# A change to a kernel

A Trainium2 kernel in raw Bass. Each change is traced through the code before it is run; then its result is given, and at the end why.

## The inputs

From the reference program:

~~~python
D_MODEL = 1024
BATCH = 1
SEQ = 512
DEPTH = 1
DA_HEADS = 8
DA_HEAD_DIM = 64
DA_V_DIM = 2 * DA_HEAD_DIM
DA_QK_W = DA_HEADS * 2 * DA_HEAD_DIM
DA_V_W = DA_HEADS * DA_V_DIM
Q_BLOCK = 128
DIL_PAIRS = ((128, 1), (512, 4), (2048, 16))
DIL_HEADS_PER_GROUP = 4
DIL_HEADS = DIL_HEADS_PER_GROUP * len(DIL_PAIRS)
DIL_HEAD_DIM = 64
DIL_W = DIL_HEADS * DIL_HEAD_DIM
DIL_OUT_W = DIL_HEADS_PER_GROUP * DIL_HEAD_DIM
N_BRANCH = 2
IN_COLS = 2 * DA_QK_W + DA_V_W + 3 * DIL_W + N_BRANCH * D_MODEL
ROPE_THETA = 500000.0
ROT_DIM = 16
D_FF = 2816
EPS = 1e-6
NEG = -1e30
DEPTH_2 = 2
N_EVEN = (DEPTH_2 + 1) // 2
N_ODD = DEPTH_2 // 2
ROPE_THETA_2 = 10000.0
BLOCK = 128
A_HEADS = 8
A_KV_HEADS = 2
A_GROUP = A_HEADS // A_KV_HEADS
A_HEAD_DIM = D_MODEL // 16
A_WINDOW = 128
A_WIDTH = A_HEADS * A_HEAD_DIM
A_KV_WIDTH = A_KV_HEADS * A_HEAD_DIM
B_WIDTH = D_MODEL // 2
POOL_WINDOWS = (2, 4, 8, 16)
B_GROUPS = len(POOL_WINDOWS)
B_GROUP_DIM = B_WIDTH // B_GROUPS
C_HEADS = 8
def setup_inputs(seed=0):
    out = dict(first_inputs(seed))
    for name, value in second_inputs(seed + 1).items():
        if name != "x":
            out[name + "_2"] = value
    return out
def setup_inputs(seed=0):
    import zlib
    import numpy as np
    out = dict(_drawn_inputs(seed))
    spreads = {}
    factors = {'g_post_ffn2': 3.168,
     'e_norm_mix_2': 6.667,
     'e_sink_2': 8.0,
     'e_pool_scale_2': 7.427,
     'o_norm_mix_2': 3.296,
     'o_g_cq_2': 21.602,
     'o_g_ckv_2': 59.238,
     'o_conv_b_2': 51.587,
     'o_lru_ba_2': 200.0,
     'o_lru_bx_2': 200.0,
     'norm_mlp_2': 9.907,
     'final_norm_2': 23.114}
    for name, (base, spread) in spreads.items():
        noise = np.random.default_rng([zlib.crc32(name.encode()), seed]).standard_normal(out[name].shape)
        drawn = base * np.exp(spread * noise) if base else spread * noise
        out[name] = __import__('jax').numpy.asarray(drawn.astype(out[name].dtype))
    for name, factor in factors.items():
        out[name] = (out[name] * factor).astype(out[name].dtype)
    return out
~~~

## The kernel

This version passes the check below. Parts that the changes do not touch are left out, as marked.

~~~python
import concourse.bass as bass
from concourse import mybir
from contextlib import ExitStack
import numpy as np
S = 512
D = 1024
FF1 = 2816
FF2 = 4096
EPS = 1e-6
NEG = -1e30
COLS = ["g_pre_ffn1:8", "g_post_ffn1:8", "g_pre_mix:8", "g_post_mix:8", "g_pre_ffn2:8", "g_post_ffn2:8",
        "g_subln:1", "e_norm:8", "pool_scale:4", "o_norm:8", "g_cq:2", "g_ckv:1", "conv_w:16", "conv_b:4",
        "ba:8", "bx:8", "lam:8", "norm_mlp:16", "final:8", "sink:8", "inv:1", "sign:1", "lamv:4"]
def col_places():
    at, out = 0, {}
# ... lines 16 to 58 left out
    for kind, n in DILATED_ORDER:
# ... lines 60 to 76 left out
    for kind, n in EVEN_ORDER:
# ... lines 78 to 122 left out
        self.i, self.free, self.was = i, (), ()
class Ring:
    def __init__(self, slots, free=()):
        self.slots = [s if isinstance(s, Slot) else Slot(s) for s in slots]
        self.i = 0
        for s in self.slots:
            s.free = free or s.free
    def full(self):
        return all(s.free is None for s in self.slots)
    def take(self):
        n = len(self.slots)
        for _ in range(n):
            s = self.slots[self.i % n]
            self.i += 1
            if s.free is not None:
                s.was, s.free = s.free, None
                return s
        raise AssertionError("every buffer is in use")
class Tile:
    def __init__(self, slot, x, m, k0):
        self.slot, self.bank, self.was, self.x, self.m, self.k0, self.end = slot, slot.i, slot.was, x, m, k0, None
    def freed(self, *events):
        self.slot.free = events
def work_order():
# ... lines 147 to 149 left out
    def put(*a):
        steps.append(a)
    bank = [Slot(i) for i in range(8)]
    G, SB, TB, MB = Ring(bank[0:6]), Ring(bank[2:6]), Ring(bank[6:7]), Ring(bank[7:8])
    T, FT, SSR, SMR = Ring(range(4)), Ring(range(2)), Ring(range(1)), Ring(range(8))
    def share_banks(n):
        G.slots = bank[0:n]
    def out_banks(n):
        SB.slots = bank[2:6] if n == 1 else bank[3:5]
        MB.slots = bank[7:8] if n == 1 else [bank[5], bank[7]]
# ... lines 160 to 226 left out
    class Sum:
# ... lines 228 to 245 left out
        def late(self):
            if self.waiting:
                q, at, tok = self.waiting
# ... lines 249 to 263 left out
        s.slot.free = (("sums", norm),)
# ... lines 265 to 272 left out
        b.free = (("var", norm),)
        b = ring.take()
        put("spread", norm, b.i, b.was, ("sm", q.i))
        q.free = (("spread", norm),)
# ... lines 277 to 280 left out
    def post_norm(s, norm, after, nxt, hfree, natural=False):
# ... lines 282 to 297 left out
        b.free = (("post", (s, 7)),)
# ... lines 299 to 309 left out
        for ks, ns in (((0, 1, 2), range(some)), ((0, 1, 2), range(some, len(keys))), ((3, 4, 5), range(len(keys)))):
# ... lines 311 to 326 left out
        u.free = (("gated", (s, f)),)
        q.free = (("v_lo", (s, f)),)
    def ffn(s, tag, nxt, natural, afree, yfree, extra):
        end = None
        after = [None] * 8
# ... lines 332 to 390 left out
    def fill(n):
        for _ in range(n):
            if filler["gen"] is None:
                return
            try:
                next(filler["gen"])
            except StopIteration:
                filler["gen"] = None
    def ensure(key):
        while key not in done:
            assert filler["gen"] is not None, key
            fill(1)
        return done[key]
    late = []
    def pipeline(units, n1, n2, ahead=False, tp=2, av=3):
        live = [None] * (av + 1)
        owed = 0.0
        units = list(units)
        def advance(u):
            if u is not None:
                next(u, None)
        for u in units + [None] * av:
            live = [u] + live[:av]
            if ahead:
                advance(live[1])
            advance(live[0])
            owed += n1
            fill(int(owed))
            owed -= int(owed)
            if not ahead:
                advance(live[1])
            advance(live[av])
            for l in list(late):
                try:
                    next(l)
                except StopIteration:
                    late.remove(l)
            advance(live[tp])
            owed += n2
            fill(int(owed))
            owed -= int(owed)
            advance(live[tp])
        for l in late:
            for _ in l:
                pass
        late.clear()
    def turn(stage, u, slot, nb, dst, after):
        for c in range(0, nb, 4):
            m = min(4, nb - c)
            tb = TB.take()
            put("turn", stage, u, c, m, slot.i, tb.i, dst.i, after, tb.was, dst.was)
            tb.free = (("turned", (stage, u, c)),)
            if c + m == nb:
                slot.free = (("turn", (stage, u, c)),)
            yield
# ... lines 446 to 462 left out
    EB = Ring(range(6), guard)
# ... lines 464 to 483 left out
    def rope(kind, key, t, after, pool=True):
# ... lines 485 to 487 left out
        r.free = s.free = ((name, key),)
# ... lines 489 to 495 left out
        q.tok = rope(("qk", q.i), key, t, q.was)
# ... lines 497 to 503 left out
            yield from qk_tile(("qd", 2 * g, 0))
            yield from qk_tile(("kd", 2 * g, 0))
# ... lines 506 to 509 left out
    def diff_unit(h, i):
        u = (h, i)
        qs, ks = ensure(("qa", h, 0)), ensure(("ka", h, 0))
        es, r = [EB.take(), EB.take()], SMR.take()
        bs = [SB.take(), SB.take()]
# ... lines 515 to 522 left out
        r.free = es[1].free = (("soft", ("diff", u)),)
        yield
        et = T.take()
        yield from turn("diff", u, es[0], 4, et, (("soft", ("diff", u)),))
        yield
        if i == 0:
            heads[h] = MB.take()
        out = heads[h]
        put("diff_out", u, et.i, out.i, out.was)
        et.free = (("out", ("diff", u)),)
        if i == 3:
            late.append(subln(h, out))
    def subln(h, out):
        o = T.take()
        put("subln_in", h, out.i, o.i, o.was)
        out.free = (("sub_in", h),)
        s = Sum(("sub", h))
        s.add(("tmps", o.i), ("sub_in", h))
        yield
        norm = ("sub", h)
        b, q = G.take(), SMR.take()
# ... lines 544 to 546 left out
        b.free = (("var", norm),)
        yield
        b = G.take()
        put("spread", norm, b.i, b.was, ("sm", q.i))
        q.free = (("spread", norm),)
        put("subln_out", h, b.i, o.i)
        b.free = (("sub_scaled", h),)
        o.free = (("oa_lo", h),)
    pipeline((diff_unit(h, i) for h in range(8) for i in range(4)), 1, 1, av=4)
# ... lines 556 to 562 stand in the diff
        t = yield from feat([("ga", n, 0)], ("h", 1))
        put("gate_a", n, t.bank, where, (t.end, *free))
        t.freed(("ga_scaled", n))
        t = yield from feat([("pa", n, 0)], ("oa",))
        put("gate_pa", n, t.bank, where, (t.end,))
        t.freed(("pa_gated", n))
        yield
    early = [("mg", 0), ("mg", 1), ("ya", 6), ("ya", 7)]
    def stream_dil():
        for kind, n in DILATED_ORDER:
            if kind == "d":
                yield from qk_tile(("qd", n, 0))
                yield from qk_tile(("kd", n, 0))
            else:
                yield from gated_a(n, early[n], va_free)
# ... lines 578 to 615 stand in the diff
        else:
            s1 = T.take()
            where = ("tmps", s1.i)
            run(gated_a(n, where, s1.was))
        t = run(feat([("gb", n, 0)], ("h", 1)))
        s2 = T.take()
        put("gate_b", n, t.bank, s2.i, (t.end, *s2.was))
        t.freed(("gb_scaled", n))
        t = run(feat([("pb", n, 0)], ("od",)))
        put("merge", n, t.bank, s2.i, where, (t.end,), a_end)
        t.freed(("pb_gated", n))
        s2.free = (("merged", n),)
# ... lines 628 to 631 left out
    after = []
    for n in range(8):
        t = run(feat([("wo", n, 0)], ("mg",)))
        put("wo_out", n, t.bank, (t.end, *a_end))
# ... lines 636 to 642 left out
    ET2, EB2 = Ring(range(2), guard), Ring(range(3), guard)
    put("even_in", guard)
    def window_means():
        for kind, g in EVEN_ORDER[2:]:
# ... lines 647 to 688 left out
    v.free = (("ev_turn", 0),)
    tb.free = (("ve", 3),)
    eouts = {}
    def even_unit(n, c, i):
# ... lines 693 to 696 left out
        es, r, b = EB2.take(), SMR.take(), SB.take()
        put("even_score", u, es.i, r.i, b.i, (tq, done[("e", 4)], *b.was), es.was, r.was)
        b.free = (("masked", ("even", u)),)
        yield
        put("soft", ("even", u), ("eb2", es.i), w, r.i)
        r.free = (("soft", ("even", u)),)
        yield
        et = ET2.take()
# ... lines 705 to 710 left out
        et.free = (("out", ("even", u)),)
# ... lines 712 to 714 left out
    pipeline((even_unit(n, c, i) for n in range(4) for c in range(2) for i in range(4)), 0.8, 0)
# ... lines 716 to 763 left out
    LT = Ring(range(9), (("softplus", 0), *guard))
    def latent(which, ts):
        norm = ("lat", which)
        s, qs = Sum(norm, LT), []
# ... lines 768 to 778 left out
        b.free = (("var", norm),)
# ... lines 780 to 782 left out
        r.free = (("spread", norm),)
# ... lines 784 to 788 left out
        b.free = (("lat_out", (which, len(qs) - 1)),)
# ... lines 790 to 853 left out
        xc.free = (("lru_ix", (tl, 1)),)
# ... lines 855 to 868 left out
        h0.free = h1.free = xg.free = (("gelu_out", tl),)
        yield
        put("parts", ("cat", 5, 4 + tl), ("lt", q.i), (("gelu_out", tl),), guard)
        q.free = (("p_lo", ("cat", 5, 4 + tl)),)
# ... lines 873 to 892 left out
        g.free = (("vo", tt),)
    closed.add(c)
    def head(h):
# ... lines 896 to 898 left out
        tok = rope(("oq", q.i), ("oq", h), t, q.was)
        t.freed(("oq_copy", h), ("shuffled", ("oq", h)))
        q.tok = (("oq_copy", h), tok)
# ... lines 902 to 906 left out
        k.tok = (("ok_copy", h), ("kr_copy", 2))
# ... lines 908 to 912 left out
    def odd_unit(h, i):
        u = (h, i)
        qs, ks = ensure(("oq", h)), ensure(("ok", h))
        es, r, b = EB3.take(), SMR.take(), SB.take()
# ... lines 917 to 919 left out
        b.free = (("exp", ("odd", u)),)
        yield
        put("soft", ("odd", u), es.i if isinstance(es.i, tuple) else ("ssb", es.i), S, r.i)
        r.free = (("soft", ("odd", u)),)
        yield
        et = T.take()
# ... lines 926 to 931 left out
        et.free = (("out", ("odd", u)),)
# ... lines 933 to 974 left out
        for _ in old:
            yield
    filler["gen"] = stream_odd()
    pipeline((odd_unit(h, i) for h in range(8) for i in range(4)), 0.9, 0.9, tp=3, av=5)
# ... lines 979 to 991 left out
        self.sem, self.n, self.at = sem, 0, {}
    def up(self, key):
        self.n += 1
        if Mark.counting:
            assert key not in self.at, key
            self.at[key] = self.n
        assert self.at[key] == self.n, key
        return self.sem, 1
# ... lines 1000 to 1006 left out
    def up(self):
        self.n += 1
        return self.sem, 1
# ... lines 1010 to 1013 left out
        self.engine, self.seen = engine, {}
    def wait_ge(self, sem, n):
        if self.seen.get(id(sem), 0) < n:
            self.seen[id(sem)] = n
            self.engine.wait_ge(sem, n)
class Dry:
    def then_inc(self, sem, n):
        return self
    def wait_ge(self, sem, n):
        pass
# ... lines 1024 to 1030 stand in the diff
    F = mybir.ActivationFunctionType
    AX = mybir.AxisListType
    MUL, ADD, SUB, MAX, MIN = A.mult, A.add, A.subtract, A.max, A.min
    places, ncols = col_places()
    plan, steps, open_sums = work_order()
    NR, NW = 2, 4
    SC = 64.0 ** -0.5
    SC3 = 96.0 ** -0.5
    Mark.counting = True
    ctx = ExitStack()
    with ctx:
# ... lines 1042 to 1056 left out
        tmps = sb("tmps", [128, 4, S])
# ... lines 1058 to 1069 left out
        banks = [ctx.enter_context(nc.psum_tensor(f"bank{i}", [128, 512], f32)) for i in range(8)]
# ... lines 1071 to 1081 left out
        with ExitStack() as ph:
            qk = sb("qk", [128, 8, S], where=ph)
            m0 = sb("m0", [128, 4, S], where=ph)
            eb = sb("eb", [128, 3072], where=ph)
            m12 = sb("m12", [128, 256], where=ph)
# ... lines 1087 to 1111 left out
            xrp = sb("xrp", [128, S + 4], where=ph)
            lt = sb("lt", [128, 5, S], where=ph)
            xch = sb("xch", [128, 2, S], f32r, ph)
        qe = xa[:, 0:5, :]
        vo = xa[:, 0:4, :]
        fx = xa[:, 4:8, :]
        spz = [fx[:, 3, 8 * i:8 * i + 8] for i in range(5)]
# ... lines 1119 to 1124 stand in the diff
            kind, i = where[0], where[-1]
            if kind == "x":
                return X(where[1])[:, i, :]
            if kind in ("y", "ya"):
# ... lines 1129 to 1136 stand in the diff
        def C(name, j=0, n=1):
            a = places[name][0] + j
            return cols[:, a:a + n]
        def DC(j, n=1):
            return dcols[:, j:j + n]
        def SM(i, a, n=1):
            return sm[:, 8 * i + a:8 * i + a + n]
# ... lines 1144 to 1149 left out
        def col_of(place):
            return rcs[:, 4 * place[1]:4 * place[1] + 4] if place[0] == "col" else SM(place[1], 4, 4)
        ld = {n: ctx.enter_context(nc.semaphore("s_ld_" + n))
              for n in ("cols", "ident", "pos", "m0", "m12", "c2", "s2", "mw", "icnt", "c3", "s3")}
# ... lines 1154 to 1159 left out
        sums, spread = mark("sums"), mark("spread")
# ... lines 1161 to 1173 left out
        score, masked, maxed, exp, soft = mark("score"), mark("masked"), mark("maxed"), mark("exp"), mark("soft")
        turn, turned, out_mm = mark("turn"), mark("turned"), mark("out")
# ... lines 1176 to 1179 left out
        p_hi, p_lo = mark("p_hi"), mark("p_lo")
# ... lines 1181 to 1193 left out
        chain = Chain(ctx.enter_context(nc.semaphore("s_dve_chain")))
# ... lines 1195 to 1201 left out
        def operand_of(x, k):
# ... lines 1203 to 1212 left out
            key = {"od": ("od", k), "cat": ("cat", x[-1], k), "dl": ("dl", k), "cq": ("cn", k), "ckv": ("cn", 2),
                   "xc": ("xc", x[-1])}[kind]
            return (*parts_of(key), p_hi[key], p_lo[key])
        def parts_of(key):
            kind, k = key[0], key[-1]
            if kind == "od":
# ... lines 1219 to 1227 left out
        for _, _, _, kts, _, w in plan:
            offs.append(place)
            place += 128 * kts * w
        def chunk(c):
            return plan[c][3] * plan[c][5], c % NR, c % NW
        def es_of(stage, i):
            if stage == "odd":
# ... lines 1235 to 1245 stand in the diff
            if kind[0] == "qe":
                return qe[:, kind[1], :], slice(0, 128), SH16, ("tables", 3)
            return (kr if kind[0] == "kr" else qh[:, kind[1], :])[64:96, :], slice(64, 96), SH16, None
        def tmps_add(s, j, q, natural):
            if not natural:
                return xa[:, j, :], xa[:, j, :], tmps[:, q, :]
            return (ya[:, j, :].rearrange("q (p r) -> q r p", r=4), tmps[:, q, :].rearrange("q (r p) -> q r p", r=4),
# ... lines 1253 to 1255 left out
        def sync(sp):
            w = Waits(sp)
            def fetch(c):
                L, i, _ = chunk(c)
                src = t["stream"][offs[c]:offs[c] + 128 * L].rearrange("(p l) -> p l", p=128)
                if c >= NR:
                    w.wait_ge(*lo[c - NR])
                sp.dma_start(wraw[i][:, 0:L], src).then_inc(s_raw[i], 16)
            fetch(0)
            fetch(1)
            for k, *a in steps:
# ... lines 1267 to 1277 left out
                elif k == "mix_masks":
                    for e in a[0]:
                        w.wait_ge(*at(e))
                    sp.dma_start(m0[:, :, :], t["mask0"]).then_inc(ld["m0"], 16)
                    sp.dma_start(m12[:, :], t["mask12"]).then_inc(ld["m12"], 16)
# ... lines 1283 to 1299 left out
        def tensor(pe):
            w = Waits(pe)
            def waits(events):
                for e in events:
                    w.wait_ge(*at(e))
            for k, *a in steps:
                if k == "mm":
# ... lines 1307 to 1309 left out
                    _, _, i = chunk(c)
                    for kk in range(k0, k1):
                        xh, xl, ev_h, ev_l = operand_of(tile.x, k)
                        sh, sl = whi[i][:, kk * cw:kk * cw + cw], wlo[i][:, kk * cw:kk * cw + cw]
                        if plan[c][0][0] == "ukn":
                            sh, sl = whi[i][:, 0:128], wlo[i][:, 0:128]
# ... lines 1316 to 1329 left out
                elif k == "mm1":
                    tile, c, kk, k, last = a
                    out = banks[tile.bank][:, :]
                    _, _, i = chunk(c)
                    xh, xl, ev_h, ev_l = operand_of(tile.x, k)
                    sh, sl = whi[i][:, kk * 128:kk * 128 + 128], wlo[i][:, kk * 128:kk * 128 + 128]
# ... lines 1336 to 1344 left out
                elif k == "tm":
                    tiles, c, k, first, last, cw = a
                    _, _, i = chunk(c)
                    kts = plan[c][3]
                    for kk in range(kts):
                        for tt in range(4):
                            xh, xl, ev_h, ev_l = operand_of(("h", 1), k)
                            xh, xl = xh[:, tt * 128:tt * 128 + 128], xl[:, tt * 128:tt * 128 + 128]
                            sh, sl = whi[i][:, kk * cw:kk * cw + cw], wlo[i][:, kk * cw:kk * cw + cw]
# ... lines 1354 to 1370 left out
                elif k == "sums":
# ... lines 1372 to 1375 left out
                    for i in range(4):
                        for n, (where, tok) in enumerate(terms):
                            waits(tok)
                            p = pe.matmul(banks[b][:, i:i + 1], buf(where)[:, i * 128:i * 128 + 128], ones[:, 0:1],
# ... lines 1380 to 1390 left out
                elif k == "lambda":
# ... lines 1392 to 1394 left out
                    pe.matmul(banks[b][:, 0:2], ones[:, :], SM(7, 0, 2), start=True, stop=True).then_inc(*lam_mm.up(0))
                elif k == "diff_score":
                    u, q, kq, bs, r, es, toks, bwas, rwas, ewas = a
                    sl = slice(u[1] * 128, u[1] * 128 + 128)
                    waits(toks)
                    for c in range(2):
                        rows = slice(64 * c, 64 * c + 64)
                        waits(bwas[c])
# ... lines 1403 to 1419 stand in the diff
                    k0, k1 = max(i - 1, 0), min(i + 2, 4)
                    waits(toks)
                    pe.matmul(banks[b][:, 0:(k1 - k0) * 128], qe[rows, n, sl], qe[rows, 4, k0 * 128:k1 * 128], start=True,
                              stop=True).then_inc(*score.up(("even", (n, c, i))))
                elif k == "odd_score":
                    (h, i), q, kq, b, r, es, toks, rwas, ewas = a
                    waits(toks)
                    pe.matmul(banks[b][:, :], qh[0:96, q, i * 128:i * 128 + 128], kh[0:96, kq, :], start=True,
                              stop=True).then_inc(*score.up(("odd", (h, i))))
                elif k == "turn":
                    stage, u, c, m, es, tb, et, after, was, ewas = a
                    src = es_of(stage, es)
                    waits(after)
                    waits(was)
                    for i in range(m):
                        p = pe.transpose(banks[tb][:, i * 128:i * 128 + 128], src[:, (c + i) * 128:(c + i) * 128 + 128],
                                         ident[:, :])
                    p.then_inc(*turn.up((stage, u, c)))
                elif k == "diff_out":
                    (h, i), et, ob, was = a
                    w.wait_ge(*turned["diff", (h, i), 0])
                    waits((("tm_act", ("va", 1, 3)), ("tm_dve", ("va", 1, 2)), *was))
                    for kt in range(4):
                        p = pe.matmul(banks[ob][:, i * 128:i * 128 + 128], va_v[:, kt, h * 128:h * 128 + 128],
# ... lines 1444 to 1461 stand in the diff
                    k0, k1 = max(i - 1, 0), min(i + 2, 4)
                    w.wait_ge(*turned["even", (n, c, i), 0])
                    w.wait_ge(*ve_m[3])
                    waits(was)
                    for kt in range(k0, k1):
                        p = pe.matmul(banks[ob][rows, sl], ve[:, kt, 64 * c:64 * c + 64],
                                      et2[:, et, (kt - k0) * 128:(kt - k0 + 1) * 128], start=kt == k0, stop=kt == k1 - 1)
                    p.then_inc(*out_mm.up(("even", (n, c, i))))
                elif k == "odd_out":
                    (h, i), et, ob, was = a
                    rows, sl = slice(64 * (h % 2), 64 * (h % 2) + 64), slice(i * 128, i * 128 + 128)
                    w.wait_ge(*turned["odd", (h, i), 0])
                    w.wait_ge(*vo_m[3])
                    waits(was)
                    for kt in range(4):
                        p = pe.matmul(banks[ob][rows, sl], vo[:, kt, h * 64:h * 64 + 64],
                                      tmps[:, et, kt * 128:kt * 128 + 128], start=kt == 0, stop=kt == 3)
                    p.then_inc(*out_mm.up(("odd", (h, i))))
                elif k == "ev_turn":
# ... lines 1481 to 1483 left out
                    for tt in range(4):
                        p = pe.transpose(banks[tb][:, tt * 128:tt * 128 + 128], tmps[:, v, tt * 128:tt * 128 + 128],
                                         ident[:, :])
                    p.then_inc(*ev_turn.up(0))
                elif k == "uv":
                    tt, c, b, was, guard = a
                    _, _, i = chunk(c)
                    sl = slice(tt * 128, tt * 128 + 128)
                    waits(was)
                    w.wait_ge(*hi[c])
                    w.wait_ge(*p_hi["cn", 2])
# ... lines 1495 to 1497 left out
                    w.wait_ge(*p_lo["cn", 2])
                    p = pe.matmul(banks[b][:, :], cn[:, 1, 2, sl], whi[i][:, 0:512], start=False, stop=True)
                    p.then_inc(*(used.up(c) if tt == 3 else uv_mm.up(tt)))
        def scalar(act):
            w = Waits(act)
            def waits(events):
                for e in events:
                    w.wait_ge(*load_of(e))
            for k, *a in steps:
# ... lines 1507 to 1520 left out
                elif k == "square":
                    key, src, where, after = a
                    waits(after)
                    act.activation(buf(where), buf(src), F.Square).then_inc(*sq.up(key))
# ... lines 1525 to 1528 left out
                elif k == "gate":
                    s, f, gb, ub, q, u, ge, ue, was, afree = a
                    w.wait_ge(*g_scaled[s, f])
                    act.activation(tmps[:, q, :], tmps[:, q, :], F.Silu).then_inc(*silu.up((s, f)))
                    w.wait_ge(*gated[s, f])
                    waits(afree)
                    act.activation(ahl[s][0][:, f % 11, :], tmps[:, q, :], F.Copy).then_inc(*v_hi.up((s, f)))
# ... lines 1536 to 1541 left out
                elif k == "relu":
                    s, f, b, q, after, afree = a
                    w.wait_ge(*relu[s, f])
                    act.activation(tmps[:, q, :], tmps[:, q, :], F.Square).then_inc(*relu_sq.up((s, f)))
                    w.wait_ge(*relu_sq[s, f])
                    waits(afree)
                    act.activation(ahl[s][0][:, f % 16, :], tmps[:, q, :], F.Copy).then_inc(*v_hi.up((s, f)))
# ... lines 1549 to 1554 left out
                elif k == "lambda":
                    b, was = a
                    w.wait_ge(*lam_mm[0])
                    act.activation(SM(7, 2, 2), banks[b][:, 0:2], F.Exp).then_inc(*lam_exp.up(0))
                elif k == "tm_out":
                    tag, n, tt, b, end, cw, c0, norm, half, guard = a
                    if tt % 2:
                        dst = va_v if tag == "va" else vd_v
                        w.wait_ge(*at(end))
                        w.wait_ge(*rstd[norm])
                        waits(guard)
                        act.activation(dst[:, tt, c0:c0 + cw], banks[b][:, 0:cw], F.Copy,
                                       scale=rcs[:, 4 * half + tt:4 * half + tt + 1]).then_inc(*tm_act.up((tag, n, tt)))
                elif k == "diff_score":
                    u, q, kq, bs, r, es, toks, bwas, rwas, ewas = a
                    for c in range(2):
                        w.wait_ge(*maxed["diff", u])
                        waits(ewas[c])
# ... lines 1573 to 1581 stand in the diff
                    w.wait_ge(*maxed["even", u])
                    act.activation(eb2[:, es, 0:wd], eb2[:, es, 0:wd], F.Exp, bias=SM(r, 1),
                                   accum_out=SM(r, 2)).then_inc(*exp.up(("even", u)))
                    act.activation(SM(r, 3), C("sink", 4 * c + n), F.Exp, bias=SM(r, 1)).then_inc(*exp.up(("sink", u)))
                elif k == "odd_score":
                    u, q, kq, b, r, es, toks, rwas, ewas = a
                    w.wait_ge(*maxed["odd", u])
                    waits(ewas)
                    act.activation(es_of("odd", es), banks[b][:, :], F.Exp, bias=SM(r, 1), scale=SC3,
                                   accum_out=SM(r, 2)).then_inc(*exp.up(("odd", u)))
                elif k == "turn":
                    stage, u, c, m, es, tb, et, after, was, ewas = a
                    w.wait_ge(*turn[stage, u, c])
                    waits(ewas)
                    act.activation(et_of(stage, et)[:, c * 128:(c + m) * 128], banks[tb][:, 0:m * 128],
                                   F.Copy).then_inc(*turned.up((stage, u, c)))
                elif k == "subln_in":
                    h, b, o, was = a
                    w.wait_ge(*out_mm["diff", (h, 3)])
                    waits(was)
                    act.activation(tmps[:, o, :], banks[b][:, :], F.Copy).then_inc(*sub_in.up(h))
                elif k == "subln_out":
                    h, b, o = a
                    w.wait_ge(*sub_scaled[h])
                    act.activation(oahi[:, h, :], tmps[:, o, :], F.Copy).then_inc(*oa_hi.up(h))
                elif k == "gate_a":
                    n, b, where, after = a
                    w.wait_ge(*ga_scaled[n])
                    act.activation(buf(where), buf(where), F.Sigmoid).then_inc(*ga_sig.up(n))
                elif k == "gate_b":
                    n, b, s2, after = a
                    w.wait_ge(*gb_scaled[n])
                    act.activation(tmps[:, s2, :], tmps[:, s2, :], F.Sigmoid).then_inc(*gb_sig.up(n))
                elif k == "merge":
                    n, b, s2, where, after, a_end = a
                    w.wait_ge(*merged[n])
                    waits(a_end)
                    act.activation(mhi[:, n, :], buf(where), F.Copy).then_inc(*mg_hi.up(n))
# ... lines 1620 to 1623 left out
                elif k == "parts":
                    key, src, after, free = a
# ... lines 1626 to 1628 left out
                    act.activation(parts_of(key)[0], frm, F.Copy).then_inc(*p_hi.up(key))
# ... lines 1630 to 1702 left out
        def vector(dve):
            w = Waits(dve)
            def waits(events):
                for e in events:
                    w.wait_ge(*load_of(e))
# ... lines 1708 to 1714 left out
            for k, *a in steps:
# ... lines 1716 to 1844 left out
                elif k == "tm_out":
                    tag, n, tt, b, end, cw, c0, norm, half, guard = a
# ... lines 1847 to 1854 left out
                elif k == "rope":
                    kind, key, b, ri, si, after, by_pool = a
                    dst, rows, shuffle, tab = rope_of(kind)
                    r, s, src = ftmps[rows, ri, :], ftmps[rows, si, :], banks[b][rows, :]
# ... lines 1859 to 1861 left out
                    if kind[0] == "kr":
                        dve.tensor_tensor(dst, src, rb[rows, :], MUL).then_inc(*chain.up())
                        w.wait_ge(*chain.now())
                        src = dst
                    dve.tensor_tensor(r, src, rc[rows, :], MUL).then_inc(*rope_cos.up(key))
                    dve.stream_shuffle(s, src, shuffle).then_inc(*shuffled.up(key))
                    if not by_pool:
                        w.wait_ge(*shuffled[key])
                        dve.tensor_tensor(s, s, rs[rows, :], MUL).then_inc(*chain.up())
                        w.wait_ge(*chain.now())
                        dve.tensor_tensor(dst, r, s, ADD).then_inc(*roped_v.up(key))
                elif k == "diff_score":
                    u, q, kq2, bs, r, es, toks, bwas, rwas, ewas = a
                    waits(rwas)
                    for c in range(2):
                        w.wait_ge(*score["diff", u, c])
                        dve.tensor_reduce(SM(r, c), banks[bs[c]][:, :], AX.X, MAX).then_inc(*chain.up())
                    w.wait_ge(*chain.now())
                    dve.tensor_scalar(SM(r, 2, 2), SM(r, 0, 2), -SC, None, MUL).then_inc(*maxed.up(("diff", u)))
                elif k == "diff_soft":
                    u, r, es = a
                    e0, e1 = buf(("eb", es[0])), buf(("eb", es[1]))
                    w.wait_ge(*exp["diff", u, 1])
                    dve.reciprocal(SM(r, 6, 2), SM(r, 4, 2)).then_inc(*chain.up())
                    w.wait_ge(*chain.now())
                    w.wait_ge(*lam[0])
                    dve.tensor_scalar(SM(r, 7), SM(r, 7), DC(17), None, MUL).then_inc(*chain.up())
                    dve.tensor_scalar(e0, e0, SM(r, 6), None, MUL).then_inc(*chain.up())
# ... lines 1890 to 1911 stand in the diff
                    wd, mo = (min(i + 2, 4) - k0) * 128, (k0 - i + 1) * 128
                    w.wait_ge(*score["even", u])
                    w.wait_ge(ld["mw"], 16)
                    waits(ewas)
                    dve.scalar_tensor_tensor(eb2[:, es, 0:wd], banks[b][:, 0:wd], SC, mw[:, mo:mo + wd], MUL,
                                             ADD).then_inc(*masked.up(("even", u)))
                    w.wait_ge(*masked["even", u])
                    waits(rwas)
                    dve.tensor_reduce(SM(r, 0), eb2[:, es, 0:wd], AX.X, MAX).then_inc(*chain.up())
                    w.wait_ge(*chain.now())
                    dve.tensor_scalar(SM(r, 1), SM(r, 0), C("sink", 4 * c + n), -1.0, MAX,
                                      MUL).then_inc(*maxed.up(("even", u)))
                    w.wait_ge(*exp["sink", u])
                    dve.tensor_tensor(SM(r, 4), SM(r, 2), SM(r, 3), ADD).then_inc(*even_den.up(u))
                elif k == "odd_score":
                    u, q, kq2, b, r, es, toks, rwas, ewas = a
                    w.wait_ge(*score["odd", u])
                    waits(rwas)
                    dve.tensor_reduce(SM(r, 0), banks[b][:, :], AX.X, MAX).then_inc(*chain.up())
                    w.wait_ge(*chain.now())
                    dve.tensor_scalar(SM(r, 1), SM(r, 0), -SC3, None, MUL).then_inc(*maxed.up(("odd", u)))
                elif k == "soft":
                    u, where, wd, r = a
                    es = buf(where)[:, 0:wd]
                    if u[0] == "even":
                        w.wait_ge(*even_den[u[1]])
                        dve.reciprocal(SM(r, 5), SM(r, 4)).then_inc(*chain.up())
                    else:
                        w.wait_ge(*exp[u])
                        dve.reciprocal(SM(r, 5), SM(r, 2)).then_inc(*chain.up())
                    w.wait_ge(*chain.now())
                    dve.tensor_scalar(es, es, SM(r, 5), None, MUL).then_inc(*soft.up(u))
                elif k == "subln_out":
# ... lines 1945 to 1951 left out
                    dve.tensor_tensor(oalo[:, h, :], tmps[:, o, :], oahi[:, h, :].bitcast(f32), SUB).then_inc(*oa_lo.up(h))
                elif k == "gate_a":
# ... lines 1954 to 1956 left out
                    dve.tensor_tensor(buf(where), banks[b][:, :], rb[:, :], MUL).then_inc(*ga_scaled.up(n))
                elif k == "gate_pa":
# ... lines 1959 to 1961 left out
                    dve.tensor_tensor(buf(where), buf(where), banks[b][:, :], MUL).then_inc(*pa_gated.up(n))
# ... lines 1963 to 1967 left out
                elif k == "merge":
                    n, b, s2, where, after, a_end = a
# ... lines 1970 to 1974 left out
                elif k == "parts":
                    key, src, after, free = a
# ... lines 1977 to 2109 left out
        def gpsimd(pool):
            w = Waits(pool)
            def waits(events):
                for e in events:
                    w.wait_ge(*load_of(e))
            for k, *a in steps:
# ... lines 2116 to 2133 left out
                elif k == "rope":
                    kind, key, b, ri, si, after, by_pool = a
                    if by_pool:
                        dst, rows, _, tab = rope_of(kind)
# ... lines 2138 to 2152 left out
                elif k == "merge":
                    n, b, s2, where, after, a_end = a
# ... lines 2155 to 2200 left out
        for engine in (sync, tensor, scalar, vector, gpsimd):
# ... lines 2202 to 2204 left out
        chain.n = 0
# ... lines 2206 to 2208 left out
        def _(e):
            sync(e)
        @block.scalar
        def _(e):
            scalar(e)
        @block.vector
        def _(e):
            vector(e)
        @block.gpsimd
        def _(e):
            gpsimd(e)
        @block.tensor
        def _(e):
            tensor(e)
def constants():
    r = np.arange(4)[:, None] + 4 * np.arange(128)[None, :]
    tok = r.reshape(-1)
    m0 = np.where(np.abs(tok[:, None] - tok[None, :]) <= 64, 0.0, NEG).astype(np.float32)
    m0 = np.ascontiguousarray(m0.reshape(4, 128, 512).transpose(1, 0, 2))
    p = np.arange(128)
    d = np.abs(p[:, None] - p[None, :])
    m12 = np.concatenate([np.where(d <= 64, 0.0, NEG), np.where((d % 4 == 0) & (d // 4 <= 64), 0.0, NEG)],
# ... lines 2231 to 2261 left out
    at = 0
# ... lines 2263 to 2298 left out
    at = 0
    for _, mat, k0, kts, c0, n in plan:
# ... lines 2301 to 2305 left out
    def put(name, vecs):
        a, n = places[name]
        flat = np.asarray(vecs).reshape(n, 128).T
        cols[:, a:a + n] = flat
    for name, src in (("g_pre_ffn1", "g_pre_ffn1"), ("g_post_ffn1", "g_post_ffn1"), ("g_pre_mix", "g_pre_mix"),
                      ("g_post_mix", "g_post_mix"), ("g_pre_ffn2", "g_pre_ffn2"), ("g_post_ffn2", "g_post_ffn2"),
                      ("g_subln", "g_subln"), ("e_norm", "e_norm_mix_2"), ("pool_scale", "e_pool_scale_2"),
                      ("o_norm", "o_norm_mix_2"), ("g_cq", "o_g_cq_2"), ("g_ckv", "o_g_ckv_2"),
                      ("conv_w", "o_conv_w_2"), ("conv_b", "o_conv_b_2"), ("ba", "o_lru_ba_2"), ("bx", "o_lru_bx_2"),
                      ("lam", "o_lru_lambda_2"), ("norm_mlp", "norm_mlp_2"), ("final", "final_norm_2")):
# ... lines 2316 to 2345 left out
~~~

## The check

Each version is built for the chip and then run in the instruction-level simulator with its race detector on. The run must end, and the outputs must be finite and agree with the reference within bounds. A version can fail by a data race, a semaphore race, a deadlock, NaN or inf, wrong values, a read of memory that it has not written, or a refusal by the build. The simulator fills memory that was never written with NaN and refuses most reads of bytes that still belong to an earlier tile.

## Change 1, to the kernel above

~~~diff
--- before.py
+++ after.py
@@ -556,7 +556,7 @@
     fill(10 ** 6)
     va_free = (("out", ("diff", (7, 3))),)
     share_banks(6)
-    EB = Ring(range(4), va_free)
+    EB, ED = Ring(range(2), va_free), Ring(range(1), va_free)
     token_major("vd", 0, 4, 512, 0, va_free)
     token_major("vd", 1, 2, 256, 512, va_free)
     def gated_a(n, where, free):
@@ -578,38 +578,43 @@
     outs = {}
     share_banks(2)
     SB.slots, TB.slots = bank[2:5], bank[5:7]
-    def dil_unit(j, i):
-        u = (j, i)
-        qs = [ensure(("qd", 2 * g + j // 2, 0)) for g in range(3)]
-        ks = [ensure(("kd", 2 * g + j // 2, 0)) for g in range(3)]
-        e0, r = EB.take(), SMR.take()
-        b0, b1 = SB.take(), SB.take()
-        put("dil_score", u, [q.i for q in qs], [k.i for k in ks], (b0.i, b1.i), r.i, e0.i,
-            [q.tok for q in qs], [k.tok for k in ks], (b0.was, b1.was), r.was, e0.was)
-        if j % 2 == 1 and i == 3:
+    def dil_unit(p, i):
+        u = (p, i)
+        qs = [ensure(("qd", 2 * g + p, 0)) for g in range(3)]
+        ks = [ensure(("kd", 2 * g + p, 0)) for g in range(3)]
+        es, r, bs = EB.take(), SMR.take(), [SB.take() for _ in range(3)]
+        put("dil_score", u, [q.i for q in qs], [k.i for k in ks], [b.i for b in bs], r.i, es.i,
+            [q.tok for q in qs], [k.tok for k in ks], [b.was for b in bs], r.was, es.was)
+        if i == 3:
             for s in qs + ks:
-                s.free = (("score", ("dil", u, 1)),)
-        b0.free, b1.free = (("masked", ("dil", u, 0)),), (("masked", ("dil", u, 1)),)
-        yield
-        put("soft", ("dil", u), ("eb768", e0.i), 768, r.i)
+                s.free = (("score", ("dil", u, 2)),)
+        bs[0].free, bs[1].free = (("masked", ("dil", u, 0, 0)),), (("masked", ("dil", u, 1, 0)),)
+        bs[2].free = (("masked", ("dil", u, 1, 1)),)
+        yield
+        put("dil_soft", u, es.i, r.i)
         r.free = (("soft", ("dil", u)),)
         yield
-        et = EB.take()
-        yield from turn("dil", u, e0, 6, et, (("soft", ("dil", u)),))
-        if j % 2 == 0 and i == 0:
-            outs[j // 2] = MB.take()
-        out = outs[j // 2]
+        et = ED.take()
+        turns = turn("dil", u, es, 12, et, (("soft", ("dil", u)),))
+        next(turns)
+        next(turns)
+        yield
+        next(turns)
+        yield
+        if i == 0:
+            outs[p] = MB.take()
+        out = outs[p]
         put("dil_out", u, et.i, out.i, out.was)
         et.free = (("out", ("dil", u)),)
-        if j % 2 == 1 and i == 3:
-            put("parts", ("od", j // 2), out.i, (("out", ("dil", u)),), ())
-            out.free = (("p_hi", ("od", j // 2)), ("p_lo", ("od", j // 2)))
+        if i == 3:
+            put("parts", ("od", p), out.i, (("out", ("dil", u)),), ())
+            out.free = (("p_hi", ("od", p)), ("p_lo", ("od", p)))
     filler["gen"] = stream_dil()
-    pipeline((dil_unit(j, i) for j in range(4) for i in range(4)), 1, 1, True)
+    pipeline((dil_unit(p, i) for p in range(2) for i in range(4)), 2, 2, True, tp=1, av=2)
     fill(10 ** 6)
     share_banks(6)
     SB.slots, TB.slots = bank[2:6], bank[6:7]
-    a_end = (("out", ("dil", (3, 3))), ("p_lo", ("od", 1)), ("p_hi", ("od", 1)))
+    a_end = (("out", ("dil", (1, 3))), ("p_lo", ("od", 1)), ("p_hi", ("od", 1)))
     for n in range(8):
         if n < EARLY:
             where, s1 = early[n], None
@@ -1024,7 +1029,7 @@
     def op(self, *a, **k):
         return self
     matmul = transpose = activation = tensor_tensor = tensor_scalar = scalar_tensor_tensor = op
-    tensor_tensor_scan = tensor_reduce = tensor_copy = stream_shuffle = reciprocal = memset = dma_start = op
+    tensor_tensor_scan = tensor_tensor_reduce = tensor_reduce = tensor_copy = stream_shuffle = reciprocal = memset = dma_start = op
 def program(nc, t):
     f32, f32r, i32 = mybir.dt.float32, mybir.dt.float32r, mybir.dt.int32
     A = mybir.AluOpType
@@ -1119,6 +1124,7 @@
         pool_chunk = head_chunks(plan)[("pool", 0, 0)]
         va_v = ya[:, :, :].rearrange("p a b -> p (a b)").rearrange("p (t n) -> p t n", t=4)
         vd_v = ya[:, 0:6, :].rearrange("p a b -> p (a b)").rearrange("p (t n) -> p t n", t=4)
+        dil_et = tmps[:, 0:3, :].rearrange("p a b -> p (a b)")
         def X(s):
             return xa if isinstance(s, int) and s < 3 else ya
         def buf(where):
@@ -1129,8 +1135,8 @@
                 return ya[:, i, :]
             if kind == "lt":
                 return lt[:, i, :] if i < 5 else fx[:, i - 5, :]
-            if kind == "eb768":
-                return eb[:, 768 * i:768 * i + 768]
+            if kind == "eb1536":
+                return eb[:, 1536 * i:1536 * i + 1536]
             if kind == "eb":
                 return eb[:, 512 * i:512 * i + 512]
             return {"tmps": tmps, "ftmps": ftmps, "ssb": ssb, "mg": mg, "eb2": eb2, "eb3": eb3}[kind][:, i, :]
@@ -1235,11 +1241,11 @@
                 return eb3[:, i[1], :] if isinstance(i, tuple) else ssb[:, 0, :]
             if stage == "even":
                 return eb2[:, i, :]
-            return buf(("eb768" if stage == "dil" else "eb", i))
+            return buf(("eb1536" if stage == "dil" else "eb", i))
         def et_of(stage, i):
             if stage == "even":
                 return et2[:, i, :]
-            return buf(("eb768" if stage == "dil" else "tmps", i))
+            return dil_et if stage == "dil" else tmps[:, i, :]
         def rope_of(kind):
             if kind[0] == "qk":
                 return qk[:, kind[1], :], slice(0, 128), SH8, ("tables", 1)
@@ -1403,17 +1409,19 @@
                         pe.matmul(banks[bs[c]][:, :], qk[rows, q, sl], qk[rows, kq, :], start=True,
                                   stop=True).then_inc(*score.up(("diff", u, c)))
                 elif k == "dil_score":
-                    (j, i), qs, ks, bs, r, e0, qtok, ktok, bwas, rwas, ewas = a
-                    u = (j, i)
-                    sl, rows = slice(i * 128, i * 128 + 128), slice(64 * (j % 2), 64 * (j % 2) + 64)
-                    waits((qtok[0], ktok[0], *bwas[0]))
-                    pe.matmul(banks[bs[0]][:, :], qk[rows, qs[0], sl], qk[rows, ks[0], :], start=True,
-                              stop=True).then_inc(*score.up(("dil", u, 0)))
+                    u, qs, ks, bs, r, es, qtok, ktok, bwas, rwas, ewas = a
+                    sl = slice(u[1] * 128, u[1] * 128 + 128)
+                    waits((*qtok, *ktok, *bwas[0], *bwas[1], *bwas[2]))
+                    for c in range(2):
+                        rows = slice(64 * c, 64 * c + 64)
+                        pe.matmul(banks[bs[c]][:, :], qk[rows, qs[0], sl], qk[rows, ks[0], :], start=True,
+                                  stop=True).then_inc(*score.up(("dil", u, c)))
                     for g in (1, 2):
-                        waits((qtok[g], ktok[g], *bwas[1]))
-                        p = pe.matmul(banks[bs[1]][:, (g - 1) * 128:g * 128], qk[rows, qs[g], sl], qk[rows, ks[g], sl],
-                                      start=True, stop=True)
-                    p.then_inc(*score.up(("dil", u, 1)))
+                        for c in range(2):
+                            rows, at0 = slice(64 * c, 64 * c + 64), 256 * c + 128 * (g - 1)
+                            p = pe.matmul(banks[bs[2]][:, at0:at0 + 128], qk[rows, qs[g], sl], qk[rows, ks[g], sl],
+                                          start=True, stop=True)
+                    p.then_inc(*score.up(("dil", u, 2)))
                 elif k == "even_score":
                     (n, c, i), es, r, b, toks, ewas, rwas = a
                     rows, sl = slice(64 * c, 64 * c + 64), slice(i * 128, i * 128 + 128)
@@ -1444,18 +1452,18 @@
                                       tmps[:, et, kt * 128:kt * 128 + 128], start=kt == 0, stop=kt == 3)
                     p.then_inc(*out_mm.up(("diff", (h, i))))
                 elif k == "dil_out":
-                    (j, i), et, ob, was = a
-                    rows, sl = slice(64 * (j % 2), 64 * (j % 2) + 64), slice(i * 128, i * 128 + 128)
-                    src = et_of("dil", et)
-                    w.wait_ge(*turned["dil", (j, i), 0])
-                    w.wait_ge(*turned["dil", (j, i), 4])
+                    (h, i), et, ob, was = a
+                    sl = slice(i * 128, i * 128 + 128)
+                    for n in (0, 4, 8):
+                        w.wait_ge(*turned["dil", (h, i), n])
                     waits((("tm_act", ("vd", 1, 3)), ("tm_dve", ("vd", 1, 2)), *was))
                     for kb in range(6):
                         g, vt = (0, kb) if kb < 4 else (kb - 3, i)
-                        c0 = (4 * g + j) * 64
-                        p = pe.matmul(banks[ob][rows, sl], vd_v[:, vt, c0:c0 + 64], src[:, kb * 128:kb * 128 + 128],
-                                      start=kb == 0, stop=kb == 5)
-                    p.then_inc(*out_mm.up(("dil", (j, i))))
+                        for c in range(2):
+                            c0, at0 = (4 * g + 2 * h + c) * 64, (6 * c + kb) * 128
+                            p = pe.matmul(banks[ob][64 * c:64 * c + 64, sl], vd_v[:, vt, c0:c0 + 64],
+                                          dil_et[:, at0:at0 + 128], start=kb == 0, stop=kb == 5)
+                    p.then_inc(*out_mm.up(("dil", (h, i))))
                 elif k == "even_out":
                     (n, c, i), et, ob, was = a
                     rows, sl = slice(64 * c, 64 * c + 64), slice(i * 128, i * 128 + 128)
@@ -1573,9 +1581,12 @@
                         act.activation(buf(("eb", es[c])), banks[bs[c]][:, :], F.Exp, bias=SM(r, 2 + c), scale=SC,
                                        accum_out=SM(r, 4 + c)).then_inc(*exp.up(("diff", u, c)))
                 elif k == "dil_score":
-                    u, e0, r = a[0], buf(("eb768", a[5])), a[4]
+                    u, es, r = a[0], es_of("dil", a[5]), a[4]
                     w.wait_ge(*maxed["dil", u])
-                    act.activation(e0, e0, F.Exp, bias=SM(r, 1), accum_out=SM(r, 2)).then_inc(*exp.up(("dil", u)))
+                    for c in range(2):
+                        s = es[:, 768 * c:768 * c + 768]
+                        act.activation(s, s, F.Exp, bias=SM(r, 2 + c),
+                                       accum_out=SM(r, 4 + c)).then_inc(*exp.up(("dil", u, c)))
                 elif k == "even_score":
                     (n, c, i), es, r, b, toks, ewas, rwas = a
                     u, wd = (n, c, i), (min(i + 2, 4) - max(i - 1, 0)) * 128
@@ -1890,22 +1901,34 @@
                     w.wait_ge(*chain.now())
                     dve.scalar_tensor_tensor(e0, e1, SM(r, 7), e0, MUL, ADD).then_inc(*soft.up(("diff", u)))
                 elif k == "dil_score":
-                    (j, i), bs, r, e0 = a[0], a[3], a[4], buf(("eb768", a[5]))
-                    u = (j, i)
-                    w.wait_ge(*score["dil", u, 0])
+                    u, qs, ks, bs, r, ei, qtok, ktok, bwas, rwas, ewas = a
+                    es = es_of("dil", ei)
                     w.wait_ge(ld["m0"], 16)
-                    waits(a[10])
-                    dve.scalar_tensor_tensor(e0[:, 0:512], banks[bs[0]][:, :], SC, m0[:, i, :], MUL,
-                                             ADD).then_inc(*masked.up(("dil", u, 0)))
-                    w.wait_ge(*score["dil", u, 1])
                     w.wait_ge(ld["m12"], 16)
-                    dve.scalar_tensor_tensor(e0[:, 512:768], banks[bs[1]][:, 0:256], SC, m12[:, :], MUL,
-                                             ADD).then_inc(*masked.up(("dil", u, 1)))
-                    w.wait_ge(*masked["dil", u, 1])
-                    waits(a[9])
-                    dve.tensor_reduce(SM(r, 0), e0, AX.X, MAX).then_inc(*chain.up())
+                    waits(rwas)
+                    waits(ewas)
+                    for c in range(2):
+                        w.wait_ge(*score["dil", u, c])
+                        dve.tensor_tensor_reduce(es[:, 768 * c:768 * c + 512], banks[bs[c]][:, :], m0[:, u[1], :], SC,
+                                                 NEG, ADD, MAX, SM(r, 4 + c)).then_inc(*masked.up(("dil", u, c, 0)))
+                    w.wait_ge(*score["dil", u, 2])
+                    w.wait_ge(*masked["dil", u, 1, 0])
+                    for c in range(2):
+                        dve.tensor_tensor_reduce(es[:, 768 * c + 512:768 * c + 768], banks[bs[2]][:, 256 * c:256 * c + 256],
+                                                 m12[:, :], SC, SM(r, 4 + c), ADD, MAX,
+                                                 SM(r, c)).then_inc(*masked.up(("dil", u, c, 1)))
+                    w.wait_ge(*masked["dil", u, 1, 1])
+                    dve.tensor_scalar(SM(r, 2, 2), SM(r, 0, 2), -1.0, None, MUL).then_inc(*maxed.up(("dil", u)))
+                elif k == "dil_soft":
+                    u, ei, r = a
+                    es = es_of("dil", ei)
+                    w.wait_ge(*exp["dil", u, 1])
+                    dve.reciprocal(SM(r, 6, 2), SM(r, 4, 2)).then_inc(*chain.up())
                     w.wait_ge(*chain.now())
-                    dve.tensor_scalar(SM(r, 1), SM(r, 0), -1.0, None, MUL).then_inc(*maxed.up(("dil", u)))
+                    for c in range(2):
+                        s = es[:, 768 * c:768 * c + 768]
+                        p = dve.tensor_scalar(s, s, SM(r, 6 + c), None, MUL)
+                    p.then_inc(*soft.up(("dil", u)))
                 elif k == "even_score":
                     (n, c, i), es, r, b, toks, ewas, rwas = a
                     u, k0 = (n, c, i), max(i - 1, 0)
~~~

### Trace

1. Hunks in order.
- EB becomes two slots, and a new one-slot ring ED starts free at `va_free`.
- `dil_unit` takes a head pair p (8 units, not 16), three SB banks, one EB slot and one ED slot. Its turn covers 12 blocks, and the pipeline is called `2, 2, True, tp=1, av=2`.
- `a_end` names `("dil", (1, 3))`.
- `Dry` gains `tensor_tensor_reduce`.
- `dil_et` is a view of `tmps[:, 0:3, :]`. `eb1536` replaces `eb768`, and `es_of`/`et_of` follow.
- PE `dil_score` writes `bs[0]`, `bs[1]` and four blocks of `bs[2]`.
- PE `dil_out` writes both column halves of the out bank.
- ACT does two Exps. DVE does four `tensor_tensor_reduce`, and `dil_soft` is new.

2. Shapes. `eb` is 3072 columns, so 2 × 1536 fits exactly. `dil_et` is 3 × 512 = 1536 columns, and 12 blocks × 128 = 1536. For p=1, c=1, g=2 the V column starts at (8+2+1)·64 = 704 and ends at 768. The transposed block is (6c+kb)·128, at most 11·128 = 1408. `bs[2]` blocks start at 0, 256, 128 and 384, and DVE reads `256 * c` for 256 columns, so g=1 and g=2 of one head lie side by side as `m12` expects.

3. Do the rings run out? In step k the order is: unit k-1 soft, unit k score, unit k-2 out, unit k-1 first two turns, then unit k-1 third turn.
- Step 0 takes EB slot A.
- Step 1 takes B, and unit 0 frees A in its third turn.
- Step 2 takes A. Unit 0's `dil_out` frees ED before unit 1 takes it.
- At the end, two `None` entries drain units 6 and 7 the same way.

SB has banks 2, 3 and 4; each unit takes all three and frees them in the same stage. MB is taken at (0,0), released at (0,3), and taken again at (1,0). The ring assertion is not met by these.

4. Does the filler outrun the qk slots? Pair 0 releases its six in the score stage of step 3, after 3·4 = 12 fills, against 7·2 = 14 fills before. The release comes no later relative to the filler.

5. Deadlock? Each wait names an earlier put, or an earlier engine within one put: score k needs `masked` of k-1; soft k-1 needs exp k-1; turn c=8 needs `turned` of c=0 on its TB bank; `turned` needs out of k-2. Every engine walks `steps` in one order, so no cycle forms.

6. Are `tmps` 0 to 2 free at the first `turned` of dil (0,0)? ED's event is out of diff (7,3), yet `subln` of head 7 also held a `tmps` slot until `oa_lo`. The ACT write waits for the PE turn, which waits for `soft` dil (0,0), a DVE instruction issued after `oa_lo` 7. The Trainium skill gives VectorE a strict FIFO queue. The kernel's rope already relies on this: the bank read by `rope_cos` is freed on the later `shuffled` alone. The ACT read into `oahi` precedes `oa_lo`, which waits for `oa_hi`.

7. Are they free afterwards? T does not know of ED. The first T writes after dil are `gate_b`, which carry `t.end`, the end of a PE group issued after the last `dil_out`. Matmuls complete in order, so the reads of `dil_et` are over. Lines 1954 to 1956 and 1963 to 1967, which hold the waits, are left out. During dil the early gates write `mg` and `ya`, not `tmps`.

8. DVE chain on SM. The first pair writes `SM(r, 4 + c)`. `w.wait_ge(*masked["dil", u, 1, 0])` covers both by count before they are read as scalars. The second pair writes `SM(r, c)`, and `masked[..., 1, 1]` is awaited before the negation into columns 2 and 3. ACT then overwrites 4 and 5 after `maxed`. `dil_soft` puts its reciprocals in 6 and 7 and waits for the chain. Only the second scaling carries `soft`; FIFO order covers the first.

9. Operands and values. Each reduce has one PSUM and one SBUF tensor, which VectorE may take. Whether scale multiplies before or after the add, mask entries are 0 or -1e30, so either reading gives the scaled score or a huge negative. The argument order of `tensor_tensor_reduce` appears on no printed line, and the Trainium skill does not say.

10. `dil_out` opens two groups in one bank, interleaved by c. Outputs lie on partitions 0–63 and 64–127, different quadrants, so `start` of one does not clear the other's bits. Both use K=128, so they differ in column tile, not row tile.

11. `dil_score`: do two row tiles meet in one bank? For c = 0 and 1 of group 0 the rows are 0:64 and 64:128, and the banks are `bs[0]` and `bs[1]`, apart. For g in (1, 2) the loop is
`rows, at0 = slice(64 * c, 64 * c + 64), 256 * c + 128 * (g - 1)` into `banks[bs[2]]`.
In unit (0,0) the sequence is rows 0:64 → columns 0:128; rows 64:128 → 256:384; rows 0:64 → 128:256; rows 64:128 → 384:512. All four cover partitions 0–127 of one bank, and no wait stands between them; only the last increments. The removed code used one `rows` per unit, and a later unit met the bank only after `masked`. The Trainium skill's PSUM page says different row tiles cannot access one bank at the same time, that software must order them, and that two such writes of one tiling mode into one bank × quadrant raise `PSUM_COLLISION` at 4 or more fp32 columns. Matmuls with different row groups overlap, about 4 ns between starts, so queue order does not close this. It recurs in all eight units.

12. Weighing. Rings, `tmps` reuse and SM traffic close. Two items remain: the unseen signature of the reduce, and step 11, where two row tiles write one bank with nothing ordering them. The second rests on printed lines and is met in the first unit. A detector that takes PE queue order as sufficient would let it through, which leaves a real chance of passing. The forecast is a PSUM bank conflict.

Verdict before the run: it fails with a data race (chance of passing: 46 in 100).

### Result

The version failed with a data race.

~~~text
PsumBankConflict: PSUM bank conflict (core 0): PE WRITE(bank2) and the earlier PE WRITE(bank2) both use PSUM bank 2, partitions 0-31, and nothing orders them: the earlier instruction is PE instruction #2921 and engine PE is only synchronized with PE instructions through #2918. PSUM collision: two Tensor Engine matmuls from different row tiles (stationary operands at SBUF partitions 0 and 64, tiling mode 64x128) write the same PSUM bank quadrant (partitions 0-127 and 0-127) without ordering. The PE array runs different row tiles of one tiling mode concurrently; on trn2 this is NRT error 1004 (PSUM_COLLISION) at 4 or more fp32 columns per matmul and silently wrong sums at 1-2 columns.
Prior Instruction I-13034 :  PE Matmult out=[dt.float32@bank2_set:[[512, 128], [1, 128]]] in=[dt.float32@qk_set+1536:[[4096, 64], [1, 128]], dt.float32@qk_set+1024:[[4096, 64], [1, 128]]] start_tensor_calc=True stop_tensor_calc=True tile_size=(64, 128) tile_position=(0, 0) 
Current Instruction I-13035 :  PE Matmult out=[dt.float32@bank2_set+256:[[512, 128], [1, 128]]] in=[dt.float32@qk_set+263680:[[4096, 64], [1, 128]], dt.float32@qk_set+263168:[[4096, 64], [1, 128]]] start_tensor_calc=True stop_tensor_calc=True tile_size=(64, 128) tile_position=(64, 0) 
~~~

## Trying a fix

Step 11 found it: I-13034 at `tile_position=(0, 0)` writes columns 0:128 of `bs[2]`, here bank2, and I-13035 at `(64, 0)` writes 256:384, without a wait. PE is synchronized only through #2918, before #2921. Each head's writes need finishing before the other's.

~~~diff
--- before.py
+++ after.py
@@ -588,5 +588,5 @@
         if i == 3:
             for s in qs + ks:
-                s.free = (("score", ("dil", u, 2)),)
+                s.free = (("score", ("dil", u, 3)),)
         bs[0].free, bs[1].free = (("masked", ("dil", u, 0, 0)),), (("masked", ("dil", u, 1, 0)),)
         bs[2].free = (("masked", ("dil", u, 1, 1)),)
@@ -1417,10 +1417,12 @@
                         pe.matmul(banks[bs[c]][:, :], qk[rows, qs[0], sl], qk[rows, ks[0], :], start=True,
                                   stop=True).then_inc(*score.up(("dil", u, c)))
-                    for g in (1, 2):
-                        for c in range(2):
+                    for c in range(2):
+                        if c == 1:
+                            w.wait_ge(*score["dil", u, 2])
+                        for g in (1, 2):
                             rows, at0 = slice(64 * c, 64 * c + 64), 256 * c + 128 * (g - 1)
                             p = pe.matmul(banks[bs[2]][:, at0:at0 + 128], qk[rows, qs[g], sl], qk[rows, ks[g], sl],
                                           start=True, stop=True)
-                    p.then_inc(*score.up(("dil", u, 2)))
+                        p.then_inc(*score.up(("dil", u, 2 + c)))
                 elif k == "even_score":
                     (n, c, i), es, r, b, toks, ewas, rwas = a
@@ -1912,5 +1914,5 @@
                         dve.tensor_tensor_reduce(es[:, 768 * c:768 * c + 512], banks[bs[c]][:, :], m0[:, u[1], :], SC,
                                                  NEG, ADD, MAX, SM(r, 4 + c)).then_inc(*masked.up(("dil", u, c, 0)))
-                    w.wait_ge(*score["dil", u, 2])
+                    w.wait_ge(*score["dil", u, 3])
                     w.wait_ge(*masked["dil", u, 1, 0])
                     for c in range(2):
~~~

Both blocks of rows 0:64 now finish before rows 64:128 touch `bs[2]`, and the next unit still waits for `masked`. The fourth count is followed by the slot release and the DVE wait, so neither comes early. The added wait names work already issued, so it cannot deadlock. What remains is what the first fault may hide: the meaning of the `tensor_tensor_reduce` arguments, the `tmps` reuse, and the first scaling without an increment. These look sound, so passing is likelier than not. Chance of passing: 77 in 100.

The patched version passed the check.

The pass confirms that PE's wait on `score` 2 orders the two row tiles in `bs[2]`; it does not prove the patch on a chip, where it was not run. The patch cures the fault. It keeps the three banks and the head pairs, and gives up the overlap between the two heads' small blocks in that bank. The feared second faults did not show. No other printed place shows the same slip.

## Why change 1 failed

The deciding rule is on the Trainium skill's PSUM page and is repeated in the message: software must order different row tiles of one tiling mode that write one PSUM bank quadrant.

In the earlier kernel one `rows` served a whole unit, and a unit wrote its bank only after the waits on `bwas`, fed by `masked`. A chip would be harmed: each block has 128 fp32 columns.

The trace in hindsight. The forecast was right, and step 11 decided it. One phrase is false: step 1 says that PE `dil_out` writes "both column halves of the out bank", but `banks[ob][64 * c:64 * c + 64, sl]` is its two partition halves at the 128 columns of `sl`, as step 10 has it. Another is not borne out: step 6 says the bank is "freed on the later `shuffled` alone", but the only printed release names two events, neither of them `rope_cos`: `("oq_copy", h), ("shuffled", ("oq", h))`.

Step 12's doubt about a detector trusting PE queue order is settled by the message. Its other doubt, the unseen argument order of `tensor_tensor_reduce`, is settled in the simulator: the patched version keeps those calls as they were and passed. The patch also leaves alone the `dil_et` reuse and the interleaved groups of step 10. Step 7 rested partly on left-out lines; steps 6 and 8 leaned on VectorE FIFO order.

To carry over. When a change lets several matmuls write one PSUM bank, list the stationary operand's start partition for each matmul: different row tiles of one tiling mode in one bank and quadrant need separate banks, or a wait or an explicit drain, even at disjoint columns.
